# A change to a kernel

A Trainium2 kernel in raw Bass. Each change is traced through the code before it is run; then its result is given, and at the end why.

## The inputs

From the reference program:

~~~python
D_MODEL = 1024
BATCH = 1
SEQ = 512
DEPTH = 2
N_GROUPS = 4
GROUP = D_MODEL // N_GROUPS
CHUNK = 64
HGRN_HEADS = 4
GLA_HEADS = 4
GLA_KEY = GROUP // (2 * GLA_HEADS)
GLA_GATE_RANK = 16
GLA_GATE_NORM = 16.0
RWKV_HEADS = 4
RWKV_HEAD = GROUP // RWKV_HEADS
RWKV_DECAY_RANK = 64
RWKV_A_RANK = 64
RWKV_V_RANK = 32
RWKV_GATE_RANK = 160
RWKV_LNX_EPS = 64e-5
RET_HEADS = 4
RET_KEY = GROUP // RET_HEADS
ROPE_BASE = 10000.0
HGRN_COLS = (GROUP, GROUP, GROUP, GROUP)
GLA_COLS = (GLA_HEADS * GLA_KEY, GLA_HEADS * GLA_KEY, GROUP, GLA_GATE_RANK, GROUP)
RWKV_COLS = (GROUP, GROUP, GROUP, RWKV_DECAY_RANK, RWKV_A_RANK, RWKV_GATE_RANK)
RET_COLS = (GROUP, GROUP, GROUP, GROUP)
MIXER_COLS = (sum(HGRN_COLS), sum(GLA_COLS), sum(RWKV_COLS), sum(RET_COLS))
IN_COLS = sum(MIXER_COLS)
FFN_DENSE = 2816
N_EXPERTS = 8
TOP_K = 2
FFN_EXPERT = 1408
N_DENSE = (DEPTH + 1) // 2
N_MOE = DEPTH // 2
DN_ALPHA = (2.0 * DEPTH) ** 0.25
DN_BETA = (8.0 * DEPTH) ** -0.25
DEPTH_2 = 1
def setup_inputs(seed=0):
    out = dict(first_inputs(seed))
    for name, value in second_inputs(seed + 1).items():
        if name != "x":
            out[name + "_2"] = value
    return out
def setup_inputs(seed=0):
    import zlib
    import numpy as np
    out = dict(_drawn_inputs(seed))
    spreads = {}
    factors = {'hgrn_lb_logits': 2.89,
     'hgrn_norm_g': 21.505,
     'gla_gate_b': 3.937,
     'gla_norm_g': 18.705,
     'rwkv_w2': 3.565,
     'rwkv_a0': 3.14,
     'rwkv_k_k': 8.0,
     'rwkv_k_a': 5.276,
     'rwkv_r_k': 4.347,
     'rwkv_lnx_g': 28.781,
     'rwkv_lnx_b': 8.0,
     'rwkv_v0': 61.192,
     'conv_b_2': 2.984,
     'b_rg_2': 40.306,
     'b_ig_2': 22.272,
     'sinks_2': 4.179,
     'ffn2_post_g_2': 3.734,
     'rwkv_v1': 8.0,
     'rwkv_v2': 8.0}
    for name, (base, spread) in spreads.items():
        noise = np.random.default_rng([zlib.crc32(name.encode()), seed]).standard_normal(out[name].shape)
        drawn = base * np.exp(spread * noise) if base else spread * noise
        out[name] = jnp.asarray(drawn.astype(out[name].dtype))
    for name, factor in factors.items():
        out[name] = (out[name] * factor).astype(out[name].dtype)
    return out
~~~

## The kernel

This version passes the check below. Parts that the changes do not touch are left out, as marked.

~~~python
import numpy as np
import concourse.bass as bass
from concourse import mybir
F32 = mybir.dt.float32
I32 = mybir.dt.int32
U32 = mybir.dt.uint32
ACT = mybir.ActivationFunctionType
ALU = mybir.AluOpType
AX = mybir.AxisListType
P = 128
SEQ = 512
D = 1024
# ... lines 13 to 15 left out
GROUP = 256
NHEAD = 4
HD = 64
# ... lines 19 to 28 left out
HQ, HF, GQ, GK, RR, RK, RV, RWA, RG, RQ, RKK = 0, 2, 4, 5, 6, 8, 10, 12, 13, 15, 17
# ... lines 30 to 32 left out
IN_PIECES = [[(0, 256)], [(256, 256)], [(512, 256)], [(768, 256)], [(1024, 256)], [(1280, 256)], [(1552, 256)],
             [(1808, 256)], [(2064, 256)], [(2320, 256)], [(2576, 256)], [(2832, 32), (1536, 96)], [(2864, 256)], [(3120, 256)], [(3376, 256)], [(3632, 256)]]
IN_UNITS = [two_tiles(HQ), two_tiles(HF), [("T", 0, 0, 256)], [("T", 256, 0, 256)], two_tiles(GQ),
            [("T", 512, 0, 256)], [("T", 768, 0, 256)], two_tiles(RR), two_tiles(RK), two_tiles(RV),
# ... lines 37 to 42 left out
IN2_UNITS = [two_tiles(2 * i) for i in range(7)] + [[("T", 0, 0, 128)]]
OUT_PIECES = [[(256 * i, 256)] for i in range(4)]
OUT_UNITS = [[("T", 256 * i, 0, 256)] for i in range(4)]
QH = 8
PRE1, PRE_MIX, PRE2, G_OUT, CONV_W, CONV_B, B_RG, B_IG, LAM = 0, 8, 16, 24, 32, 48, 52, 56, 60
TOKW = 1536
PAR = {}
# ... lines 50 to 55 stand in the diff
HT0 = TOK0 + TT * TOKW
ARENA = 44672
WSP0 = 2 * DT * SEQ
assert TOK0 + TT * TOKW == SCR and WSP0 + PSPL * 2 * DT * PW <= FT0 - D and HT0 + PRAW * DT * PW <= ARENA
# ... lines 60 to 84 left out
NCF = sum(n for _, n in CF.values())
# ... lines 86 to 93 left out
class Signal:
    def __init__(self, nc, name):
        self.sem, self.base, self.sent = nc.alloc_semaphore(name), 0, 0
    def up(self, n=1, times=1):
        self.sent += n * times
        return self.sem, n
    def at(self, n):
        return self.sem, self.base + n
class Steps:
    def __init__(self, eng, count):
        self.eng, self.count = eng, count
    def __call__(self, ins):
        ins.then_inc(*self.count.up())
    def wait(self):
        self.eng.wait_ge(*self.count.at(self.count.sent))
    def link(self, ins):
        self(ins)
        self.wait()
# ... lines 112 to 117 stand in the diff
            off = self.placed if at is None else at + self.arena_at
            if at is None:
                self.placed += (n + 7) // 8 * 8
            return nc.alloc_sbuf_tensor_at(name, [P, n], dt, offset=base + 4 * off)[:, :]
# ... lines 122 to 124 left out
        self.PAR = place("par_sb", 2 * NPAR + 12)
        self.SM = place("small", P)
# ... lines 127 to 152 left out
    def sig(self, name):
        if name not in self.counts:
            self.counts[name] = Signal(self.nc, name)
        return self.counts[name]
    def close(self):
        for s in self.counts.values():
            s.base, s.sent = s.base + s.sent, 0
    def cf(self, name):
        a, n = CF[name]
        return self.CF[:, a:a + n]
    def par(self, l, name, i=0):
        a = PAR[name][0] + l * NPAR + i
        return self.PAR[:, a:a + 1]
    def bank(self, b, n=HALF):
        return self.PS[:, b * HALF:b * HALF + n]
    def first_units(self, gate, up, kind="ffn", n=2):
# ... lines 169 to 174 left out
    def stage_ffn(self, passes, gate_w, up_w, down_w):
        nc, H, XR, HID, TMP = self.nc, self.H, self.XR, self.HID, self.TMP
        GSPL, DSPL, GRAW, DRAW = self.GSPL, self.DSPL, self.GRAW, self.DRAW
# ... lines 178 to 182 left out
        G, N = passes * FU, passes * 2 * FU
# ... lines 184 to 332 left out
    def ft(self, i, n=1):
        return self.A[:, FT0 + i * SEQ:FT0 + (i + n) * SEQ]
    def tok(self, col, n=GROUP):
        return self.area(TOK0, TT, TOKW)[:, :, col:col + n]
    def stage_load(self, ahead):
        nc, ap = self.nc, self.ap
        loaded = self.sig("inputs_loaded")
        with nc.Block() as block:
            @block.sync
            def _(sp):
                sp.dma_start(self.H, ap["x"][0].rearrange("(t p) d -> p t d", p=P)).then_inc(*loaded.up(16))
                sp.dma_start(self.CF[:, :], ap["const_f"]).then_inc(*loaded.up(16))
                sp.dma_start(self.PAR[:, 0:2 * NPAR], ap["par"]).then_inc(*loaded.up(16))
# ... lines 346 to 350 left out
            def _(act):
                for n in ("gate_up_hi_ready", "down_hi_ready", "silu_done", "hidden_hi_ready", "scatter_matrix_ready", "tokens_hi_ready", "outputs_hi_ready"):
# ... lines 353 to 358 stand in the diff
            def _(pe):
                for n in ("gate_up_products", "down_products", "pick_turned", "gathered", "scattered"):
                    pe.sem_inc(*self.sig("moe_" + n).up(8))
        self.close()
    def stage_to_feature(self, src, dst, scale=None, src_factor=None, split=None, ahead=None):
        nc, PS = self.nc, self.PS
        turned, moved, parts, read = self.sig("turned_to_feature"), self.sig("feature_tile_copied"), self.sig("feature_tile_split"), self.sig("source_scaled")
        ident = self.cf("ident")
        with nc.Block() as block:
            @block.sync
            def _(sp):
                if ahead is not None:
                    ahead(sp)
            @block.tensor
            def _(pe):
                for k in range(DT):
                    for t in range(TT):
                        mm = nc.tensor.transpose(PS[:, k * HALF + t * P:k * HALF + (t + 1) * P], src[:, t, k * P:(k + 1) * P], ident)
                    mm.then_inc(*turned.up())
            @block.scalar
            def _(act):
                for k in range(DT):
                    act.wait_ge(*turned.at(k + 1))
                    if split is not None:
                        nc.scalar.activation(split[:, 0, k, :], self.bank(k), ACT.Copy, scale=1.0 if scale is None else scale(k)).then_inc(*parts.up())
                    elif k % 2 == 0:
                        nc.scalar.activation(dst[:, k, :], self.bank(k), ACT.Copy, scale=1.0 if scale is None else scale(k)).then_inc(*moved.up())
            @block.vector
            def _(dve):
                for k in range(DT):
# ... lines 389 to 392 left out
                    elif k % 2 == 1:
# ... lines 394 to 396 left out
                        else:
                            nc.vector.tensor_scalar(dst[:, k, :], self.bank(k), scale(k), None, ALU.mult).then_inc(*moved.up())
# ... lines 399 to 402 left out
        self.close()
    def load_piece(self, sp, w, pieces, raw_at, p):
        width, at = sum(n for _, n in pieces[p]), 0
        raw = self.area(raw_at, PRAW, DT * PW)[:, p % PRAW, 0:DT * width].rearrange("p (k c) -> p k c", k=DT)
        for c, n in pieces[p]:
            sp.dma_start(raw[:, :, at:at + n], w[:, c:c + n].rearrange("(k p) c -> p k c", p=P)).then_inc(*self.sig(f"w_piece_loaded{p % PRAW}").up(16))
# ... lines 409 to 415 stand in the diff
        copied = [self.sig("projection_copied_act"), self.sig("projection_copied_dve")]
# ... lines 417 to 424 stand in the diff
            def _(sp):
                for p in range(PRAW, len(pieces)):
                    sp.wait_ge(*hi.at(p - PRAW + 1))
                    sp.wait_ge(*lo.at(p - PRAW + 1))
# ... lines 429 to 436 stand in the diff
                    kind, _, c, n = u
                    if j == 0 or flat[j - 1][0] != p:
# ... lines 439 to 445 stand in the diff
                        for k in range(part * per, (part + 1) * per):
                            first, last = k == part * per, k == (part + 1) * per - 1
                            if kind == "F":
# ... lines 449 to 457 left out
                    if j + 1 == len(flat) or flat[j + 1][0] != p:
                        pe.wait_ge(*done.at(j + 1))
                        pe.sem_inc(*used.up())
            @block.scalar
            def _(act):
                j = 0
                for p in range(len(pieces) + 1):
                    if p < len(pieces):
                        act.wait_ge(*loaded[p % PRAW].at(dmas(p)))
                        if p >= PSPL:
# ... lines 468 to 477 stand in the diff
                for p in range(len(pieces) + 1):
                    if p < len(pieces):
                        dve.wait_ge(*hi.at(p + 1))
# ... lines 481 to 498 stand in the diff
        step = self.sig("dve_steps")
        q, f = self.ft(HQ, 2), self.ft(HF, 2)
        lb, om = SM[:, 64:66], SM[:, 66:68]
        a0, a1 = PAR["lb0"][0] + l * NPAR, PAR["lb1"][0] + l * NPAR
# ... lines 503 to 527 left out
    def stage_gla_gates(self, l, g, x):
        nc, ap = self.nc, self.ap
        loaded, mm_done, x_ready, log_done, step = (self.sig(n) for n in (
# ... lines 531 to 533 left out
        astep = self.sig("act_steps")
        with nc.Block() as block:
            @block.sync
            def _(sp):
                sp.dma_start(w2, ap["gla_gate_w2"][l]).then_inc(*loaded.up(16))
            @block.tensor
            def _(pe):
                pe.wait_ge(*loaded.at(16))
                nc.tensor.matmul(self.bank(0), w2, self.ft(LOW)[GLR_ROW:GLR_ROW + 16, :], start=True, stop=True).then_inc(*mm_done.up())
# ... lines 543 to 554 left out
            def _(act):
                s = Steps(act, astep)
                act.wait_ge(*x_ready.at(1))
                s.link(nc.scalar.activation(g, x, ACT.Abs))
                s.link(nc.scalar.activation(g, g, ACT.Exp, scale=-1.0))
                nc.scalar.activation(g, g, ACT.Ln, bias=1.0).then_inc(*log_done.up())
# ... lines 561 to 569 left out
        step, astep, diff, exps, qk, mms, taken, cleared, bare, sums = (self.sig(n) for n in (
            "dve_steps", "act_steps", "decay_difference", "decay_factor", "decayed_qk_ready", "score_products", "scores_taken", "scores_cleared",
            "bare_queries_ready", "decay_sums"))
# ... lines 573 to 652 left out
    def stage_state(self, S, Qc, KD, DEC, V, T, kd, O, KT, Z):
        nc, PS = self.nc, self.PS
        turned, kt_ready, out_mm, z_mm, z_ready, o_ready, step = (self.sig(n) for n in (
            "key_turned", "key_token_major_ready", "chunk_output_products", "state_products", "state_ready", "chunk_output_ready", "dve_steps"))
        hpt = P // kd
        N = hpt * HD
        s_v = S.rearrange("p (n i) -> p n i", i=P)
        with nc.Block() as block:
# ... lines 661 to 683 left out
            def _(dve):
# ... lines 685 to 687 left out
                for c in range(TT - 1):
                    dve.wait_ge(*z_mm.at(c + 1))
                    z = Z[:, c, :].rearrange("p (j n) -> p j n", n=N)
                    own = (self.HSUM if kd == HD else self.GMASK).unsqueeze(1).broadcast_to([P, T, N])
# ... lines 692 to 701 left out
            def _(act):
                for c in range(TT):
                    act.wait_ge(*out_mm.at(c + 1))
                    nc.scalar.activation(O[:, c, :], self.bank(4 + c, GROUP), ACT.Copy).then_inc(*o_ready.up())
        self.close()
    def stage_head_norm(self, O, SQ, gate, out, eps, center=False, gain=None, bias=None, bonus=None, silu_gate=True):
        nc, SM = self.nc, self.SM
        step, var_ready, root_ready, gate_ready = self.sig("dve_steps"), self.sig("head_variance_ready"), self.sig("head_root_ready"), self.sig("head_gate_ready")
        N = TT * NHEAD
# ... lines 711 to 715 left out
        with nc.Block() as block:
# ... lines 717 to 740 left out
            def _(act):
                if silu_gate:
                    nc.scalar.activation(gate, gate, ACT.Silu).then_inc(*gate_ready.up())
                act.wait_ge(*var_ready.at(1))
                nc.scalar.activation(var, var, ACT.Sqrt).then_inc(*root_ready.up())
# ... lines 746 to 768 stand in the diff
                for i, x in enumerate((q, k)):
                    for j in range(2):
                        mm = nc.tensor.matmul(self.bank(2 * i + j), self.SWAP, x[:, j * SEQ:(j + 1) * SEQ], start=True, stop=True)
                mm.then_inc(*swapped.up())
                pe.wait_ge(*rotated.at(1))
                for c in range(TT):
                    for h in range(NHEAD):
# ... lines 776 to 802 stand in the diff
                    s.link(nc.vector.tensor_tensor(t3(x), t3(x), bc(cs), ALU.mult))
                    if i == 0:
                        s.link(nc.vector.tensor_tensor(x, x, tmp, ALU.add))
                s.link(nc.vector.tensor_tensor(k, k, tmp, ALU.add))
                nc.vector.tensor_scalar(k, k, HD ** -0.5, None, ALU.mult).then_inc(*rotated.up())
                dve.wait_ge(*rotated.at(1))
# ... lines 809 to 820 left out
    RW_AT, RW_BT, RW_KT, RW_VT = 4096, 5120, 6144, 7168
    RW_M, RW_MAK, RW_MRB, RW_MRK = 8192, 10240, 12288, 14336
    RW_T, RW_U, RW_X, RW_PT = 16384, 18432, FT0, FT0 + 2048
    RW_SMALL = HT0 + DT * SEQ
    RW_Z = 20480
    RW_C, RW_LR, RW_KK, RW_G, RW_T1, RW_T2 = (TOK0 + 1024 * i for i in range(6))
# ... lines 827 to 837 stand in the diff
        g2a, g2b = self.area(self.RW_T + 256, 256), self.area(self.RW_T + 512, 256)
# ... lines 839 to 847 left out
        with nc.Block() as block:
# ... lines 849 to 856 left out
                    sp.dma_start(v2, ap["rwkv_v2"][l - 1]).then_inc(*loaded.up(16))
# ... lines 858 to 871 stand in the diff
                nc.vector.tensor_tensor(t1, kk, kk, ALU.mult).then_inc(*kk_sq.up())
                s.link(nc.vector.memset(rst, 1.0))
                s.link(nc.vector.memset(chunk(rst)[:, :, 0:1], 0.0))
                dve.wait_ge(*gates.at(4))
# ... lines 876 to 879 left out
                nc.vector.tensor_tensor(t2, c, t2, ALU.subtract).then_inc(*cum_ready.up())
# ... lines 881 to 903 left out
                dve.wait_ge(*exps.at(3))
# ... lines 905 to 909 left out
                for j in range(2):
                    s(nc.vector.scalar_tensor_tensor(two(r)[j], two(r)[j], self.par(l, "r_k", j), two(k)[j], ALU.mult, ALU.mult))
# ... lines 912 to 918 stand in the diff
                act.wait_ge(*mms.at(1))
                for j in range(2):
                    nc.scalar.activation(two(t2)[j], self.bank(j), ACT.Sigmoid, bias=self.par(l, "w0", j)).then_inc(*gates.up())
                for j in range(2):
                    nc.scalar.activation(two(a)[j], self.bank(2 + j), ACT.Sigmoid, bias=self.par(l, "a0", j)).then_inc(*gates.up())
                s(nc.scalar.activation(gt, PS[:, 4 * HALF:6 * HALF], ACT.Copy))
                if l > 0:
                    act.wait_ge(*v_mm.at(2))
                    for j in range(2):
                        nc.scalar.activation(two(At)[j], self.bank(2 + j), ACT.Sigmoid, bias=self.par(l, "v0", j)).then_inc(*v_cp.up())
# ... lines 929 to 936 left out
            def _(pe):
# ... lines 938 to 951 left out
                if l > 0:
                    pe.wait_ge(*gates.at(4))
                    for j in range(2):
                        mm = nc.tensor.matmul(self.bank(0)[0:32, :], v1[:, j, :], two(v)[j], start=j == 0, stop=j == 1)
                    mm.then_inc(*v_mm.up())
                    pe.wait_ge(*v_cp.at(1))
                    for j in range(2):
                        mm = nc.tensor.matmul(self.bank(2 + j), v2[:, j * P:(j + 1) * P], t32, start=True, stop=True)
                    mm.then_inc(*v_mm.up())
        self.close()
# ... lines 962 to 968 stand in the diff
        pairs = [(Bt, Am, self.RW_M, STRICT), (Kt, Am, self.RW_MAK, STRICT), (Bt, Rm, self.RW_MRB, INCL), (Kt, Rm, self.RW_MRK, INCL)]
        turns = [(At, self.RW_AT), (Bt, self.RW_BT), (Kt, self.RW_KT), (v, self.RW_VT)]
        n3 = lambda x: x.rearrange("p (n i) -> p n i", i=P)
        bonus = self.area(self.RW_SMALL + 16, 16)
        with nc.Block() as block:
            @block.gpsimd
            def _(pool):
                for i, o in enumerate((self.RW_M, self.RW_MAK, self.RW_MRB, self.RW_MRK)):
                    nc.gpsimd.memset(self.area(o, 2048), 0.0).then_inc(*cleared.up())
            @block.tensor
            def _(pe):
# ... lines 980 to 987 left out
                def turn(i):
                    for c in range(TT):
                        for j in range(2):
                            o = 2048 + i % 2 * 1024 + c * GROUP + j * P
                            mm = nc.tensor.transpose(PS[:, o:o + P], turns[i][0][:, j * SEQ + c * P:j * SEQ + (c + 1) * P], self.cf("ident"))
                    mm.then_inc(*turned.up())
# ... lines 994 to 1010 left out
            def _(dve):
                for x, src in ((Am, At), (Rm, Rt)):
                    for i in range(2):
                        own, other = slice(i * HD, (i + 1) * HD), slice((1 - i) * HD, (2 - i) * HD)
# ... lines 1015 to 1021 left out
                U = n3(self.area(self.RW_U, 2048))
# ... lines 1023 to 1026 left out
            def _(act):
                for i, (_, o) in enumerate(turns):
                    act.wait_ge(*turned.at(i + 1))
                    nc.scalar.activation(self.area(o, 1024), PS[:, 2048 + i % 2 * 1024:3072 + i % 2 * 1024], ACT.Copy).then_inc(*copied.up())
                act.wait_ge(*turned.at(5))
                nc.scalar.activation(bonus, PS[:, 2048:2064], ACT.Copy).then_inc(*copied.up())
        self.close()
    def stage_rwkv_solve(self):
# ... lines 1035 to 1037 left out
        M, T, U, X = (self.area(o, NHEAD, TT, P) for o in (self.RW_M, self.RW_T, self.RW_U, self.RW_X))
# ... lines 1039 to 1064 left out
            def _(act):
                for l in range(1, LEVELS):
                    for h in range(NHEAD):
                        act.wait_ge(*x_mm.at((l - 1) * NHEAD + h + 1))
                        nc.scalar.activation(X[:, h, :, :], b3(h), ACT.Copy).then_inc(*x_ready.up())
# ... lines 1070 to 1083 left out
    def stage_rwkv_scan(self):
        nc, PS = self.nc, self.PS
        pre_mm, y_ready, p_ready, u0_mm, u0_ready, sa_mm, sa_ready, z_mm, z_ready, o_mm, o_ready, step = (self.sig(n) for n in (
            "rwkv_precomputed", "rwkv_y_ready", "rwkv_p_ready", "rwkv_u0_products", "rwkv_u0_ready", "rwkv_sa_products", "rwkv_sa_ready",
            "state_products", "state_ready", "chunk_output_products", "chunk_output_ready", "dve_steps"))
        U = self.area(self.RW_U, NHEAD, TT, P)
# ... lines 1090 to 1095 left out
        rows = lambda h: slice((h % 2) * HD, (h % 2) * HD + HD)
# ... lines 1097 to 1164 left out
            def _(act):
                act.wait_ge(*pre_mm.at(1))
                nc.scalar.activation(PT, PS[:, 1024:2048], ACT.Copy).then_inc(*p_ready.up())
                for c in range(TT):
                    act.wait_ge(*o_mm.at(c + 1))
                    nc.scalar.activation(O[:, c, :], self.bank(c, GROUP), ACT.Copy).then_inc(*o_ready.up())
# ... lines 1171 to 1175 left out
        self.stage_stream(w, OUT_PIECES, OUT_UNITS, FT0, copy_out, engines=1)
# ... lines 1177 to 1180 left out
        loaded, var_ready, root_ready, step, normed = (self.sig(n) for n in ("gain_rows_loaded", "variance_ready", "root_ready", "dve_steps", "rows_normed"))
        with nc.Block() as block:
            @block.sync
            def _(sp):
                sp.dma_start(G, row_g.partition_broadcast(P)).then_inc(*loaded.up(16))
                sp.dma_start(Bb, row_b.partition_broadcast(P)).then_inc(*loaded.up(16))
# ... lines 1187 to 1205 left out
            def _(act):
                act.wait_ge(*var_ready.at(1))
                nc.scalar.activation(rs, rs, ACT.Sqrt).then_inc(*root_ready.up())
        self.close()
    def stage_router(self, router):
        nc, SM = self.nc, self.SM
# ... lines 1212 to 1214 left out
        gates = SM[:, 0:32].rearrange("p (t e) -> p t e", e=8)
        loaded, mms, centred, exped, step = (self.sig(n) for n in ("router_loaded", "router_products", "router_centred", "router_exped", "dve_steps"))
# ... lines 1217 to 1219 left out
            def _(sp):
                sp.dma_start(rw, router.rearrange("(k p) e -> p k e", p=P)).then_inc(*loaded.up(16))
            @block.tensor
            def _(pe):
                pe.wait_ge(*loaded.at(16))
                for t in range(TT):
                    for k in range(DT):
                        mm = nc.tensor.matmul(self.PS[:, t * 8:(t + 1) * 8], self.HT[:, k, t * P:(t + 1) * P], rw[:, k, :], start=k == 0, stop=k == DT - 1)
                mm.then_inc(*mms.up())
# ... lines 1229 to 1255 left out
            def _(act):
                act.wait_ge(*centred.at(1))
                nc.scalar.activation(pr, lg, ACT.Exp).then_inc(*exped.up())
        self.close()
    def block_one(self):
# ... lines 1261 to 1267 left out
        row = lambda i: self.area(FT0 - 1024 + i * GROUP, GROUP)
        pieces_in = lambda l: self.first_pieces(ap["w_in"][l], IN_PIECES, HT0)
        self.stage_load(pieces_in(0))
# ... lines 1271 to 1277 stand in the diff
            self.stage_head_norm(O, SQ, self.tok(256), ygrp(0), RMS_EPS, gain=row(0))
            self.stage_gla_gates(l, g1, x1)
            self.stage_decay_scores(self.ft(GQ), self.ft(GK), g1, 1, 32, S, Qc[:, 0:SEQ], KD[:, 0:SEQ], DEC[:, 0:4], 0)
            self.stage_state(S, Qc, KD, DEC, self.tok(512), 1, 32, O, KT[:, 0:SEQ].rearrange("p (c n) -> p c n", n=P), Z)
            self.stage_head_norm(O, SQ, self.tok(768), ygrp(1), RMS_EPS, gain=row(1))
            self.stage_retention_scores(S, Qc, KD, DEC, 0)
            self.stage_state(S, Qc, KD, DEC, self.tok(1024), 2, HD, O, KT.rearrange("p (c n) -> p c n", n=GROUP), Z)
# ... lines 1285 to 1307 left out
            self.stage_layer_norm(rows[l * 5 + 2], rows[l * 5 + 3])
            if l == 0:
                self.stage_to_feature(self.H, None, split=self.XR, ahead=pieces_in(1))
    def stage_slots(self, ahead):
        nc, H, HR, SM = self.nc, self.H, self.HR, self.SM
        sel, selc, tri, ones = self.area(SLOT_TMP, TT, 8), self.area(SLOT_TMP + 32, TT, 8), self.area(SLOT_TMP + 64, P), self.area(SLOT_TMP + 192, P)
# ... lines 1314 to 1320 stand in the diff
            def _(sp):
                sp.dma_start(self.IOTA, self.ap["slot_iota"].partition_broadcast(P)).then_inc(*iota_in.up(16))
                ahead(sp)
                sp.wait_ge(*iota_in.at(16))
            @block.scalar
            def _(act):
                nc.scalar.activation(HR[:, 0], H, ACT.Copy).then_inc(*rounded.up())
# ... lines 1328 to 1352 left out
            def _(pe):
                pe.wait_ge(*ready.at(1))
                flat = lambda x: x.rearrange("p t e -> p (t e)")
                nc.tensor.matmul(self.bank(0, 32), tri, flat(sel), start=True, stop=False)
                nc.tensor.matmul(self.bank(0, 32), ones, flat(selc), start=False, stop=True)
                nc.tensor.matmul(self.bank(1, 8), ones, tot, start=True, stop=True).then_inc(*mms.up())
        self.close()
    def stage_moe(self, gate_w, up_w, down_w):
        nc, H, HR, HID, TMP, XE, PSEL, PT, YE = self.nc, self.H, self.HR, self.HIDS, self.TMP, self.XE, self.PSEL, self.PT, self.YE
        GSPL, DSPL, GRAW, DRAW, SM = self.GSPL, self.DSPL, self.GRAW, self.DRAW, self.SM
        N, E, DU = CAP, N_EXPERTS, 2 * FU
        gates = SM[:, 0:32].rearrange("p (t e) -> p t e", e=8)
# ... lines 1365 to 1376 left out
        def before(f, L):
# ... lines 1378 to 1625 left out
        loaded, copied = self.sig("inputs_loaded"), self.sig("residual_added")
        with nc.Block() as block:
            @block.sync
            def _(sp):
                sp.dma_start(self.PAR[:, 0:64], ap["par2"]).then_inc(*loaded.up(16))
                sp.wait_ge(*loaded.at(16))
            @block.vector
            def _(dve):
                nc.vector.tensor_copy(self.X2, self.H).then_inc(*copied.up())
        self.close()
    def root_mean_square(self, dve, s, x, junk, ss, n, eps, var_ready, root_ready, factor=1.0):
# ... lines 1637 to 1644 left out
    def norm_factor(self, dve, s, ss, sums, var_ready, root_ready, nth, factor=1.0):
# ... lines 1646 to 1658 left out
        step, sums, var_ready, root_ready, factor_ready, normed = (self.sig(n) for n in (
            "dve_steps", "squares_summed", "variance_ready", "root_ready", "norm_factor_ready", "rows_normed"))
# ... lines 1661 to 1671 left out
            def _(dve):
                s = Steps(dve, step)
                self.norm_factor(dve, s, ss, sums, var_ready, root_ready, 1)
                dve.sem_inc(*factor_ready.up())
                for t in (0, 2):
                    s(nc.vector.tensor_scalar(H[:, t, :], X2[:, t, :], ss[:, t:t + 1], None, ALU.mult))
        self.close()
    def stage_post_norm(self, row, factor, last=False):
        nc, H, X2, out = self.nc, self.H, self.X2, self.ap["out"]
        ss, ss2, G, junk = self.SM[:, 64:68], self.SM[:, 68:72], self.area(0, D), self.area(4096, TT, D)
        step, sums, var_ready, root_ready, factor_ready, added, scaled, normed, loaded, stored = (self.sig(n) for n in (
# ... lines 1683 to 1686 left out
            def _(sp):
                sp.dma_start(G, row.partition_broadcast(P)).then_inc(*loaded.up(16))
                if last:
                    for t in range(TT):
                        sp.wait_ge(*added.at(t + 1))
                        sp.dma_start(out[0, t * P:(t + 1) * P, :], X2[:, t, :]).then_inc(*stored.up(16))
                    sp.wait_ge(*stored.at(16 * TT))
# ... lines 1694 to 1726 left out
        self.close()
    def stage_lru(self, YT, rl):
        nc, ap, PS = self.nc, self.ap, self.PS
        x, gate = (self.ft(i, 4).rearrange("p (j t) -> p j t", t=SEQ) for i in (L2X, L2G))
        xc, r, ig, th, u, h = (self.area(o, 4, SEQ) for o in (0, 2048, 4096, 6144, 8192, 12288))
        Wr, Wi = self.area(10240, 4, P), self.area(10752, 4, P)
# ... lines 1733 to 1739 stand in the diff
            def _(pool):
                for w in (Wr, Wi):
                    nc.gpsimd.memset(w, 0.0).then_inc(*zeroed.up())
            @block.sync
            def _(sp):
                sp.wait_ge(*zeroed.at(2))
                for w, name in ((Wr, "w_rg_2"), (Wi, "w_ig_2")):
                    src = ap[name][0].rearrange("(j b) i o -> b i j o", b=2)
                    for b in range(2):
                        a = slice(b * HD, (b + 1) * HD)
                        sp.dma_start(w[a, :, a], src[b]).then_inc(*loaded.up(16))
# ... lines 1751 to 1826 left out
    def stage_attention(self, YT, ra):
        nc, ap, PS = self.nc, self.ap, self.PS
        q, k = self.ft(L2Q, 4), self.ft(L2K, 2)
# ... lines 1830 to 1833 left out
        MA, snk = self.area(18432, 256), self.area(18688, QH)
        mx, dn = ([self.area(o + HG * i, HG) for i in range(2)] for o in (18696, 18704))
# ... lines 1836 to 1842 stand in the diff
        turned_at = 3 * 1024
        with nc.Block() as block:
            @block.sync
            def _(sp):
                sp.dma_start(MA, ap["window"]).then_inc(*loaded.up(16))
                sp.dma_start(snk, ap["rows"][13, 0:QH].partition_broadcast(P)).then_inc(*loaded.up(16))
# ... lines 1849 to 1941 left out
    def out_two(self, w, rl, ra):
        nc = self.nc
        def copy_out(engine, u, t, b):
            y, n = self.H[:, t, u[1]:u[1] + u[3]], u[3]
            step = self.sig("dve_steps")
            nc.vector.tensor_scalar(y, self.bank(b, n), rl[:, t:t + 1], None, ALU.mult).then_inc(*step.up())
            nc.vector.wait_ge(*step.at(step.sent))
            return nc.vector.scalar_tensor_tensor(y, self.bank(b)[:, n:2 * n], ra[:, t:t + 1], y, ALU.mult, ALU.add)
# ... lines 1950 to 1956 stand in the diff
                ahead(sp)
            @block.scalar
            def _(act):
                for k in range(DT):
                    nc.scalar.activation(XR[:, 0, k, :], x[:, k, :], ACT.Copy).then_inc(*rounded.up())
            @block.vector
            def _(dve):
                for k in range(DT):
                    dve.wait_ge(*rounded.at(k + 1))
                    nc.vector.tensor_tensor(XR[:, 1, k, :], x[:, k, :], XR[:, 0, k, :].bitcast(F32), ALU.subtract).then_inc(*rest.up())
        self.close()
    def block_two(self):
# ... lines 1969 to 1971 left out
        rows = ap["rows"]
# ... lines 1973 to 1983 left out
        self.stage_to_feature(H, None, scale=col(PRE_MIX), split=self.XR, ahead=self.first_pieces(ap["w_in_2"][0], IN2_PIECES, HT0))
# ... lines 1985 to 1991 left out
def shape_constants():
    ar = np.arange(P)
    j, i = ar[:, None], ar[None, :]
    cf = np.zeros((P, NCF), np.float32)
# ... lines 1996 to 2036 left out
    par = []
# ... lines 2038 to 2042 left out
    rows = []
# ... lines 2044 to 2075 left out
~~~

## The check

Each version is built for the chip and then run in the instruction-level simulator with its race detector on. The run must end, and the outputs must be finite and agree with the reference within bounds. A version can fail by a data race, a semaphore race, a deadlock, NaN or inf, wrong values, a read of memory that it has not written, or a refusal by the build. The simulator fills memory that was never written with NaN and refuses most reads of bytes that still belong to an earlier tile.

## Change 1, to the kernel above

~~~diff
--- before.py
+++ after.py
@@ -50,6 +50,8 @@
 for _name, _n in (("lb0", 2), ("lb1", 2), ("gate_b", 1), ("mu", 9), ("w0", 2), ("a0", 2), ("k_k", 2), ("k_a", 2), ("r_k", 2), ("v0", 2)):
     PAR[_name] = (sum(n for _, n in PAR.values()), _n)
 NPAR = sum(n for _, n in PAR.values())
+OWN_MU = 96
+ROT0 = 20480
 SCR = 38912
 FT0 = 23040
 TOK0 = FT0 + NFT * SEQ
@@ -112,6 +114,7 @@
 class Kernel:
     def __init__(self, nc, ap):
         self.nc, self.ap, self.counts = nc, ap, {}
+        self.rotary = nc.dram_tensor("rotary", (2, P, SEQ), F32, kind="Internal").ap()
         base = (nc.sbuf_base + 31) // 32 * 32
         self.placed = 0
         def place(name, n, at=None, dt=F32):
@@ -353,6 +356,10 @@
                     act.sem_inc(*self.sig("moe_" + n).up(8))
             @block.vector
             def _(dve):
+                dve.wait_ge(*loaded.at(80))
+                for l in range(2):
+                    a = PAR["mu"][0] + l * NPAR
+                    nc.vector.tensor_scalar(self.SM[:, OWN_MU + 9 * l:OWN_MU + 9 * l + 9], self.PAR[:, a:a + 9], -1.0, 1.0, ALU.mult, ALU.add).then_inc(*self.sig("dve_steps").up())
                 for n in ("gate_up_lo_ready", "down_lo_ready", "hidden_product_done", "hidden_lo_ready", "sum_done", "pick_ready", "part_sums_ready", "tokens_lo_ready", "outputs_lo_ready"):
                     dve.sem_inc(*self.sig("moe_" + n).up(8))
             @block.tensor
@@ -409,7 +416,7 @@
             at += n
     def first_pieces(self, w, pieces, raw_at):
         return lambda sp: [self.load_piece(sp, w, pieces, raw_at, p) for p in range(PRAW)]
-    def stage_stream(self, w, pieces, units, raw_at, copy_out, parts=1, engines=2, row=None):
+    def stage_stream(self, w, pieces, units, raw_at, copy_out, parts=1, engines=2, row=None, shift=None, beside=None):
         nc, XR, WSPL = self.nc, self.XR, self.WSPL
         loaded = [self.sig(f"w_piece_loaded{r}") for r in range(PRAW)]
         hi, lo, used, done, row_loaded = (self.sig(n) for n in ("w_piece_hi_ready", "w_piece_lo_ready", "w_piece_used", "projection_products", "gain_rows_loaded"))
@@ -417,8 +424,11 @@
         raw = self.area(raw_at, PRAW, DT * PW)
         width = [sum(n for _, n in p) for p in pieces]
         flat = [(p, u, t) for p, us in enumerate(units) for u in us for t in (range(TT) if u[0] == "T" else [0])]
-        turn = lambda j: j % 2 if engines == 2 else 1
-        nth = lambda j: j // 2 + 1 if engines == 2 else j + 1
+        shifted = [shift is not None and shift(u) is not None for _, u, _ in flat]
+        turns = [1 if engines == 1 or shifted[j] else j % 2 for j in range(len(flat))]
+        turn = lambda j: turns[j]
+        nth = lambda j: turns[:j + 1].count(turns[j])
+        scaled = self.sig("projection_own_part_ready")
         dmas = lambda p: 16 * sum(len(x) for x in pieces[p % PRAW + PRAW:p + 1:PRAW])
         with nc.Block() as block:
             @block.sync
@@ -429,8 +439,12 @@
                     self.load_piece(sp, w, pieces, raw_at, p)
                     if p == PRAW and row is not None:
                         sp.dma_start(self.area(FT0 - D, D), row.partition_broadcast(P)).then_inc(*row_loaded.up(16))
+                    if beside is not None:
+                        beside(sp, p)
                 if row is not None:
                     sp.wait_ge(*row_loaded.at(16))
+                if beside is not None:
+                    beside(sp, None)
             @block.tensor
             def _(pe):
                 for j, (p, u, t) in enumerate(flat):
@@ -439,7 +453,7 @@
                         pe.wait_ge(*hi.at(p + 1))
                         pe.wait_ge(*lo.at(p + 1))
                     if j >= 8:
-                        pe.wait_ge(*copied[turn(j)].at(nth(j - 8)))
+                        pe.wait_ge(*copied[turn(j - 8)].at(nth(j - 8)))
                     ws = [WSPL[p % PSPL][:, s, 0:DT * width[p]].rearrange("p (k c) -> p k c", k=DT)[:, :, c:c + n] for s in range(2)]
                     for part in range(parts):
                         per = DT // parts
@@ -468,10 +482,16 @@
                             act.wait_ge(*used.at(p - PSPL + 1))
                         nc.scalar.activation(WSPL[p % PSPL][:, 0, 0:DT * width[p]], raw[:, p % PRAW, 0:DT * width[p]], ACT.Copy).then_inc(*hi.up())
                     while j < len(flat) and flat[j][0] < p:
-                        if turn(j) == 0:
+                        if shifted[j]:
+                            act.wait_ge(*done.at(j + 1))
+                            out, _, own = shift(flat[j][1])
+                            nc.scalar.activation(out, self.bank(j % 8), ACT.Copy, scale=own).then_inc(*scaled.up())
+                        elif turn(j) == 0:
                             act.wait_ge(*done.at(j + 1))
                             copy_out(0, flat[j][1], flat[j][2], j % 8).then_inc(*copied[0].up())
                         j += 1
+                    if beside is not None:
+                        beside(act, p)
             @block.vector
             def _(dve):
                 j = 0
@@ -481,18 +501,72 @@
                         nc.vector.tensor_tensor(WSPL[p % PSPL][:, 1, 0:DT * width[p]], raw[:, p % PRAW, 0:DT * width[p]],
                                                 WSPL[p % PSPL][:, 0, 0:DT * width[p]].bitcast(F32), ALU.subtract).then_inc(*lo.up())
                     while j < len(flat) and flat[j][0] < p:
-                        if turn(j) == 1:
+                        if shifted[j]:
+                            dve.wait_ge(*scaled.at(sum(shifted[:j + 1])))
+                            out, before, _ = shift(flat[j][1])
+                            nc.vector.scalar_tensor_tensor(out[:, 1:SEQ], self.bank(j % 8)[:, 0:SEQ - 1], before, out[:, 1:SEQ], ALU.mult, ALU.add).then_inc(*copied[1].up())
+                        elif turn(j) == 1:
                             dve.wait_ge(*done.at(j + 1))
                             copy_out(1, flat[j][1], flat[j][2], j % 8).then_inc(*copied[1].up())
                         j += 1
-        self.close()
-    def project(self, w, pieces, units, row, ft, tok):
+                    if beside is not None:
+                        beside(dve, p)
+        self.close()
+    def project(self, w, pieces, units, row, ft, tok, l=None, beside=None):
         nc = self.nc
         def copy_out(engine, u, t, b):
             kind, where, _, n = u
             out, src = (tok(where, n)[:, t, :], self.bank(b, n)) if kind == "T" else (ft(where)[0:n, :], self.bank(b)[0:n, :])
             return nc.vector.tensor_copy(out, src) if engine else nc.scalar.activation(out, src, ACT.Copy)
-        self.stage_stream(w, pieces, units, HT0, copy_out, row=row)
+        def shift(u):
+            i = u[1] - RR
+            if l is None or u[0] == "T" or not 0 <= i < 9:
+                return None
+            return ft(u[1]), self.par(l, "mu", i), self.SM[:, OWN_MU + 9 * l + i:OWN_MU + 9 * l + i + 1]
+        self.stage_stream(w, pieces, units, HT0, copy_out, row=row, shift=shift, beside=beside)
+    def rotary_beside(self):
+        nc, ap = self.nc, self.ap
+        ang, n1, x = (self.area(ROT0 + SEQ * i, SEQ) for i in range(3))
+        pos = n1.bitcast(I32)
+        loaded, step, angles, trig, stored = (self.sig(n) for n in ("positions_loaded", "dve_steps", "angles_ready", "sines_ready", "rotary_stored"))
+        MAGIC = 12582912.0
+        C1, C2 = 6.28125, 0.0019350051879882812
+        C3 = float(2.0 * np.pi - C1 - C2)
+        LIM = 3.1415925
+        def turn(dve, turn):
+            s = Steps(dve, step)
+            s.link(nc.vector.tensor_scalar(n1, ang, 1.0 / (2.0 * np.pi), turn, ALU.mult, ALU.add))
+            s.link(nc.vector.tensor_scalar(n1, n1, MAGIC, None, ALU.add))
+            s.link(nc.vector.tensor_scalar(n1, n1, MAGIC, None, ALU.subtract))
+            s.link(nc.vector.scalar_tensor_tensor(x, n1, -C1, ang, ALU.mult, ALU.add))
+            s.link(nc.vector.scalar_tensor_tensor(x, n1, -C2, x, ALU.mult, ALU.add))
+            s.link(nc.vector.scalar_tensor_tensor(x, n1, -C3, x, ALU.mult, ALU.add))
+            s.link(nc.vector.tensor_scalar(x, x, turn * 2.0 * np.pi, None, ALU.add))
+            nc.vector.tensor_scalar(x, x, LIM, -LIM, ALU.min, ALU.max).then_inc(*angles.up())
+        def beside(eng, p):
+            if eng is nc.sync:
+                if p == 2:
+                    nc.sync.dma_start(pos, ap["positions"][0].partition_broadcast(P)).then_inc(*loaded.up(16))
+                if p in (8, 13):
+                    i = p // 13
+                    nc.sync.wait_ge(*trig.at(i + 1))
+                    nc.sync.dma_start(self.rotary[i], x).then_inc(*stored.up(16))
+                if p is None:
+                    nc.sync.wait_ge(*stored.at(32))
+            elif eng is nc.scalar:
+                if p in (5, 11):
+                    nc.scalar.wait_ge(*angles.at(p // 11 + 1))
+                    nc.scalar.activation(x, x, ACT.Sin).then_inc(*trig.up())
+            elif p == 3:
+                s = Steps(nc.vector, step)
+                nc.vector.wait_ge(*loaded.at(16))
+                s.link(nc.vector.tensor_copy(ang, pos))
+                s.link(nc.vector.tensor_scalar(ang, ang, self.cf("invf"), None, ALU.mult))
+                turn(nc.vector, 0.0)
+            elif p == 9:
+                nc.vector.wait_ge(*stored.at(16))
+                turn(nc.vector, 0.25)
+        return beside
     def stage_hgrn_gates(self, l, k):
         nc, SM = self.nc, self.SM
         sig_done, f_done, lb_ready, act_done = self.sig("hgrn_sigmoid_done"), self.sig("hgrn_f_done"), self.sig("hgrn_lb_step"), self.sig("hgrn_log_done")
@@ -746,23 +820,19 @@
         self.close()
     def stage_retention_scores(self, S, Qc, KD, DEC, base):
         nc, ap, PS = self.nc, self.ap, self.PS
-        loaded, step, asteps, swapped, rotated, mms, angles, trig = (self.sig(n) for n in (
-            "retention_tables_loaded", "dve_steps", "act_steps", "rotary_swapped", "rotary_ready", "score_products", "angles_ready", "sines_ready"))
+        loaded, step, swapped, rotated, mms = (self.sig(n) for n in (
+            "retention_tables_loaded", "dve_steps", "rotary_swapped", "rotary_ready", "score_products"))
         q, k = self.ft(RQ, 2), self.ft(RKK, 2)
-        pos = self.area(base, SEQ).bitcast(I32)
-        ang, n1, sn, cs = (self.area(base + SEQ * i, SEQ) for i in (1, 2, 3, 4))
+        sn, cs = self.area(base + SEQ * 3, SEQ), self.area(base + SEQ * 4, SEQ)
         tab = self.area(base + SEQ * 5, NRET)
         tmp = self.area(base + SEQ * 5 + 1088, 2 * SEQ)
-        MAGIC = 12582912.0
-        C1, C2 = 6.28125, 0.0019350051879882812
-        C3 = float(2.0 * np.pi - C1 - C2)
-        LIM = 3.1415925
         t3 = lambda x: x.rearrange("p (a t) -> p a t", t=SEQ)
         bc = lambda x: x.unsqueeze(1).broadcast_to([P, 2, SEQ])
         with nc.Block() as block:
             @block.sync
             def _(sp):
-                sp.dma_start(pos, ap["positions"][0].partition_broadcast(P)).then_inc(*loaded.up(16))
+                sp.dma_start(sn, self.rotary[0]).then_inc(*loaded.up(16))
+                sp.dma_start(cs, self.rotary[1]).then_inc(*loaded.up(16))
                 sp.dma_start(tab, ap["ret_c"]).then_inc(*loaded.up(16))
             @block.tensor
             def _(pe):
@@ -776,27 +846,10 @@
                         r, col = (h % 2) * HD, (h // 2) * SEQ + c * P
                         mm = nc.tensor.matmul(self.bank(4 + h)[:, c * P:(c + 1) * P], k[r:r + HD, col:col + P], q[r:r + HD, col:col + P], start=True, stop=True)
                 mm.then_inc(*mms.up())
-            @block.scalar
-            def _(act):
-                for i, x in enumerate((sn, cs)):
-                    act.wait_ge(*angles.at(i + 1))
-                    nc.scalar.activation(x, x, ACT.Sin).then_inc(*trig.up())
             @block.vector
             def _(dve):
                 s = Steps(dve, step)
-                dve.wait_ge(*loaded.at(32))
-                s.link(nc.vector.tensor_copy(ang, pos))
-                s.link(nc.vector.tensor_scalar(ang, ang, self.cf("invf"), None, ALU.mult))
-                for i, (x, turn) in enumerate(((sn, 0.0), (cs, 0.25))):
-                    s.link(nc.vector.tensor_scalar(n1, ang, 1.0 / (2.0 * np.pi), turn, ALU.mult, ALU.add))
-                    s.link(nc.vector.tensor_scalar(n1, n1, MAGIC, None, ALU.add))
-                    s.link(nc.vector.tensor_scalar(n1, n1, MAGIC, None, ALU.subtract))
-                    s.link(nc.vector.scalar_tensor_tensor(x, n1, -C1, ang, ALU.mult, ALU.add))
-                    s.link(nc.vector.scalar_tensor_tensor(x, n1, -C2, x, ALU.mult, ALU.add))
-                    s.link(nc.vector.scalar_tensor_tensor(x, n1, -C3, x, ALU.mult, ALU.add))
-                    s.link(nc.vector.tensor_scalar(x, x, turn * 2.0 * np.pi, None, ALU.add))
-                    nc.vector.tensor_scalar(x, x, LIM, -LIM, ALU.min, ALU.max).then_inc(*angles.up())
-                dve.wait_ge(*trig.at(2))
+                dve.wait_ge(*loaded.at(48))
                 dve.wait_ge(*swapped.at(1))
                 for i, x in enumerate((q, k)):
                     s.link(nc.vector.tensor_tensor(t3(tmp), t3(PS[:, 2 * i * HALF:(2 * i + 2) * HALF]), bc(sn), ALU.mult))
@@ -827,11 +880,9 @@
     RW_O, RW_U0 = FT0 + 15 * SEQ, FT0 + 17 * SEQ
     def stage_rwkv_gates(self, l):
         nc, ap, PS = self.nc, self.ap, self.PS
-        loaded, step, astep, shifted, lowrank, mms, gates, v_mm, v_cp, kk_sq, kk_sum, kk_root, root, cum_ready, exps = (self.sig(n) for n in (
-            "rwkv_weights_loaded", "dve_steps", "act_steps", "rwkv_shifted", "rwkv_low_rank_ready", "rwkv_gate_products", "rwkv_gates_ready",
+        loaded, step, astep, lowrank, mms, gates, v_mm, v_cp, kk_sq, kk_sum, kk_root, root, cum_ready, exps = (self.sig(n) for n in (
+            "rwkv_weights_loaded", "dve_steps", "act_steps", "rwkv_low_rank_ready", "rwkv_gate_products", "rwkv_gates_ready",
             "rwkv_value_products", "rwkv_value_step", "rwkv_kk_squares", "rwkv_kk_sums", "rwkv_kk_clamped", "rwkv_kk_norm", "decay_sums", "rwkv_decay_factors"))
-        X = self.ft(RR, 9).rearrange("p (n t) -> p n t", t=SEQ)
-        Dd = self.area(8192, 9, SEQ)
         r, k, v = self.ft(RR, 2), self.ft(RK, 2), self.ft(RV, 2)
         wa, g0, g1 = self.ft(RWA), self.ft(RG), self.ft(LOW)[0:32, :]
         w2a2 = self.area(self.RW_T, 256)
@@ -858,14 +909,6 @@
             @block.vector
             def _(dve):
                 s = Steps(dve, step)
-                s(nc.vector.tensor_tensor(Dd[:, 0:8, 1:SEQ], X[:, 0:8, 0:SEQ - 1], X[:, 0:8, 1:SEQ], ALU.subtract))
-                s(nc.vector.tensor_tensor(Dd[0:32, 8, 1:SEQ], X[0:32, 8, 0:SEQ - 1], X[0:32, 8, 1:SEQ], ALU.subtract))
-                s(nc.vector.tensor_scalar(Dd[:, 0:8, 0:1], X[:, 0:8, 0:1], -1.0, None, ALU.mult))
-                s.link(nc.vector.tensor_scalar(Dd[0:32, 8, 0:1], X[0:32, 8, 0:1], -1.0, None, ALU.mult))
-                for j in range(9):
-                    n = 32 if j == 8 else P
-                    nc.vector.scalar_tensor_tensor(X[0:n, j, :], Dd[0:n, j, :], self.par(l, "mu", j)[0:n, :], X[0:n, j, :], ALU.mult, ALU.add).then_inc(*shifted.up())
-                dve.wait_ge(*shifted.at(9))
                 for j in range(2):
                     s(nc.vector.tensor_scalar(two(kk)[j], two(k)[j], self.par(l, "k_k", j), None, ALU.mult))
                 s.wait()
@@ -912,7 +955,6 @@
             @block.scalar
             def _(act):
                 s = Steps(act, astep)
-                act.wait_ge(*shifted.at(9))
                 nc.scalar.activation(wa[0:64, :], wa[0:64, :], ACT.Tanh).then_inc(*lowrank.up())
                 nc.scalar.activation(g0, g0, ACT.Sigmoid).then_inc(*lowrank.up())
                 nc.scalar.activation(g1, g1, ACT.Sigmoid).then_inc(*lowrank.up())
@@ -962,7 +1004,7 @@
     def stage_rwkv_scores(self, l):
         nc, PS = self.nc, self.PS
         heads_ready, mms, taken, turned, copied, step, cleared = (self.sig(n) for n in (
-            "rwkv_heads_apart", "score_products", "scores_taken", "rwkv_turned", "rwkv_token_major_ready", "dve_steps", "scores_cleared"))
+            "rwkv_heads_apart", "score_products", "scores_taken", "turned_to_feature", "rwkv_token_major_ready", "dve_steps", "scores_cleared"))
         At, Bt, Rt, Kt = (self.area(o, 1024) for o in (self.RW_A, self.RW_B, self.RW_R, self.RW_K))
         v, r = self.ft(RV, 2), self.ft(RR, 2)
         Am, Rm = self.area(self.RW_T1, 2, 1024), self.area(self.RW_C, 2, 1024)
@@ -1271,7 +1313,7 @@
         self.stage_to_feature(self.H, None, split=self.XR)
         for l in range(2):
             rows = ap["rows"]
-            self.project(ap["w_in"][l], IN_PIECES, IN_UNITS, rows[l * 5 + 4], self.ft, self.tok)
+            self.project(ap["w_in"][l], IN_PIECES, IN_UNITS, rows[l * 5 + 4], self.ft, self.tok, l=l, beside=self.rotary_beside() if l == 0 else None)
             self.stage_hgrn_gates(l, kf)
             self.stage_decay_scores(self.ft(HQ, 2), kf, self.ft(HF, 2), 2, HD, S, Qc, KD, DEC, 0)
             self.stage_state(S, Qc, KD, DEC, self.tok(0), 2, HD, O, KT.rearrange("p (c n) -> p c n", n=GROUP), Z)
@@ -1314,7 +1356,7 @@
         tot, mx, nb = self.area(SLOT_TMP + 320, 8), self.area(SLOT_TMP + 328, 1), self.area(SLOT_TMP + 329, 1)
         gates = SM[:, 0:32].rearrange("p (t e) -> p t e", e=8)
         SVW = self.SVW
-        step, rounded, ready, mms, iota_in = (self.sig(n) for n in ("dve_steps", "tokens_rounded", "slot_inputs_ready", "slot_products", "slot_iota_loaded"))
+        step, rounded, ready, mms, iota_in = (self.sig(n) for n in ("dve_steps", "feature_tile_split", "slot_inputs_ready", "slot_products", "slot_iota_loaded"))
         FAR = -4096.0
         with nc.Block() as block:
             @block.sync
@@ -1733,7 +1775,7 @@
         ls, l1, ones = self.area(11264, 4), self.area(11268, 4), self.area(11272, 1)
         zeroed, loaded, step, astep, conv_ready, mms, gates, lam_ready, logits, th_ready, var_ready, root_ready, gelu_ready, sq_ready, sum_mm = (self.sig(n) for n in (
             "lru_weights_zeroed", "mixer_tables_loaded", "dve_steps", "act_steps", "lru_conv_ready", "lru_gate_products", "lru_gates_ready",
-            "lru_lambda_ready", "lru_log_a_ready", "lru_tanh_ready", "lru_square_ready", "root_ready", "lru_gelu_ready", "lru_squares_ready", "lru_square_sums"))
+            "lru_lambda_ready", "lru_log_a_ready", "lru_tanh_ready", "variance_ready", "root_ready", "lru_gelu_ready", "lru_squares_ready", "lru_square_sums"))
         col = lambda base, j: self.PAR[:, base + j:base + j + 1]
         with nc.Block() as block:
             @block.gpsimd
@@ -1836,7 +1878,7 @@
         O, SQ = self.area(18944, TT, 512), self.area(12288, TT, 512)
         loaded, step, mms, p_in, p_out, turned, pt_ready, o_mm, o_ready, var_ready, root_ready, y_mm, y_ready = (self.sig(n) for n in (
             "mixer_tables_loaded", "dve_steps", "score_products", "softmax_centred", "softmax_exped", "probabilities_turned", "probabilities_ready",
-            "chunk_output_products", "chunk_output_ready", "variance_ready", "root_ready", "attention_turned", "attention_feature_ready"))
+            "chunk_output_products", "chunk_output_ready", "variance_ready", "root_ready", "turned_to_feature", "feature_tile_copied"))
         slot = lambda h: 2 * (h % 2) + h // 2
         w0 = lambda u: P if u < 2 else 0
         sc = lambda u: PS[:, 1024 * (u % 3):1024 * (u % 3) + 1024]
@@ -1950,7 +1992,7 @@
         self.stage_stream(w, OUT_PIECES, OUT_UNITS, FT0, copy_out, parts=2, engines=1)
     def stage_split(self, x, ahead):
         nc, XR = self.nc, self.XR
-        rounded, rest = self.sig("x_rounded"), self.sig("x_rest_ready")
+        rounded, rest = self.sig("feature_tile_split"), self.sig("feature_tile_copied")
         with nc.Block() as block:
             @block.sync
             def _(sp):
~~~

### Trace

1. The hunks in order.
   - Constants: `OWN_MU = 96`, `ROT0 = 20480`.
   - `__init__`: DRAM tensor `rotary`, (2, 128, 512).
   - `stage_load`: DVE waits `loaded.at(80)` and writes 1 - mu to `SM` columns 96 to 113.
   - `stage_stream`: `shift` and `beside`, per-unit `turns`, semaphore `projection_own_part_ready`.
   - `project`: builds `shift`. `rotary_beside`: sine and cosine made during the layer 0 projection.
   - `stage_retention_scores`: tables loaded by DMA; the sine work and the ACT block removed.
   - `stage_rwkv_gates`: the token shift, with semaphore `shifted`, removed.
   - `stage_rwkv_scores`, `stage_slots`, `stage_lru`, `stage_attention`, `stage_split`: semaphores renamed to existing names.

2. `rotary` space: does ROT0 overlap the weight splits? `WSP0 = 2 * DT * SEQ` is 8192, and each split takes 2*8*256 = 4096 columns. The assert bounds the end by `FT0 - D` = 22016, so PSPL is at most 3, ending at 20480. `ang`, `n1`, `x` cover 20480 to 22016, and the gain row starts at 22016. They touch without overlapping. `HT0` is 38912, so the raw pieces are elsewhere; ARENA 44672 allows PRAW up to 2. The stage uses 16 pieces.

3. `stage_load`: is 80 the true total? Three DMAs of 16 are printed (48), and lines 346 to 350 are left out. The call passes `ahead`, and the last hidden line must be the scalar decorator; two more table loads, the `ahead` call and a wait would give 80, but this cannot be confirmed. Each DMA adds 16 only when its data has landed, as the Trainium skill's DMA page states of the full increment, so a wait for the full total covers PAR. The input is fp32 SBUF, the output fp32 SBUF, both immediates: legal on DVE. SM has 128 columns and 114 are needed. The printed users take 0:32 and 64:72. The head-norm and layer-norm column choices are left out, so survival of columns 105 to 113 through layer 0 rests on unseen lines.

4. Shift arithmetic. The old form was X + mu*(X[t-1] - X), and (1 - mu)*X at t = 0. The new form has ACT write `own`*X over 512 columns, then DVE writes `out[:, 1:SEQ]` as mu*bank[0:511] + out[1:512]. Column 0 stays (1 - mu)*X. The two agree, since the bank still holds the unscaled products.

   Tile 14, the ninth, mixes 32 RWKV rows with GLA rows from `(1536, 96)`. The old code limited mu to 32 rows there; the new code uses all 128. If the padding rows of mu are zero, own is 1, before is 0, and the GLA rows are unchanged. The packing of `par` is left out. The range `0 <= i < 9` covers tiles 6 to 14 exactly; RQ at 15 is outside, and GQ 4 and GK 5 are below.

5. Bank ordering for shifted units. ACT waits `done.at(j + 1)`, reads the bank, increments `scaled`. DVE waits `scaled.at(sum(shifted[:j + 1]))`, reads the same bank and increments `copied[1]`. For the first shifted unit the value is 1, for the ninth 9. ACT alone increments `scaled`, in order. So ACT and DVE never meet in one bank for a unit, and the PE reuse waits `copied[turn(j - 8)].at(nth(j - 8))`. With `turns` no longer periodic, j - 8 may belong to another engine than j; the changed line uses the turn of j - 8, and `nth` counts earlier entries of that engine. Both engines walk `flat` in order, so the counts match. The second operand of the DVE op is SBUF, so only one input is from PSUM, which the Trainium skill's PSUM page requires.

6. Does the new DVE dependence on ACT make a cycle? In pass p ACT first issues `hi` of p, then scales pieces below p. DVE in pass p waits `hi.at(p + 1)`, does `lo`, then copies pieces below p. Thus its `scaled` waits are met by ACT in the same pass. ACT's `used.at(p - PSPL + 1)` concerns a piece whose PE waits on older copies, which both engines make in earlier passes. No cycle follows. With `engines=1` every turn is 1, and `nth(j)` is j + 1 as before.

7. `beside` on its schedule, with sync passes 2 to 15, others 0 to 16.
   - Sync pass 2 loads positions into `n1`; DVE pass 3 waits 16, copies to `ang`, links, then overwrites `n1`.
   - The first angle sets `angles` to 1; ACT pass 5 waits 1, does Sin, `trig` 1.
   - Sync pass 8 waits `trig` 1 and stores; `8 // 13` is 0. Piece 8 was loaded before that wait, and ACT pass 5 needs only pieces through 5.
   - DVE pass 9 waits `stored` 16 before writing `x` again. It needs piece 9, loaded by sync pass 9 after the store is issued.
   - ACT pass 11 waits `angles` 2; sync pass 13 waits `trig` 2, stores entry 1; the final call waits 32.

   No wait depends on a later item of its own chain. Each dependent DVE step uses `link`, which supplies the semaphore that a same-engine read-after-write needs by the skill's DVE page. The dispatch `eng is nc.sync` assumes that the block hands out the same engine objects; the kernel already mixes `act` with `nc.scalar`, and nothing printed contradicts it.

8. Retention: who writes `sn` and `cs`? Both are filled from `self.rotary`, stored and waited in layer 0's projection, and layer 1 reads the same tensor. Three DMAs make 48, and DVE waits 48 before reading, replacing the old 32 plus `trig.at(2)`. The base 0 area offsets 1536 and 2048 are unchanged. The deleted names `ang`, `n1`, `asteps` show no later use in printed lines.

9. RWKV gates: the removed waits on `shifted` protected tiles that the previous projection now finishes. DVE reads k; ACT does Tanh and Sigmoid in place on `wa`, `g0`, `g1`, which the printed DVE lines do not touch. Nothing printed still reads `Dd` or `X`.

10. Renamed semaphores: can two producers meet? `close()` rebases each count after the stage's block, and every rename is within one stage. `stage_split` gives `feature_tile_split` to ACT and `feature_tile_copied` to DVE; attention has `turned_to_feature` and `chunk_output_ready` apart. `variance_ready` in the LRU stage stands beside `root_ready`, a different name. Eight names vanish and three arrive, so the semaphore supply is eased. These close.

11. Weighing: no printed line yields a fault. The riskiest new access is the DVE read of a bank that ACT has just read, closed by `dve.wait_ge(*scaled.at(sum(shifted[:j + 1])))`; reuse of `x` is closed by `nc.vector.wait_ge(*stored.at(16))`. The residue is unseen: the total of 80, SM columns from 96, and the mu padding. The forecast is a pass.

Verdict before the run: it passes the check (chance of passing: 77 in 100).

### Result

The version passed the check. It also gave the right result on a Trainium2 chip.

## Why change 1 passed

A near version deadlocked:

~~~text
DeadlockException: Deadlock detected!
simulate(): machine quiescent with 48 timeline(s) still parked — deadlock:
  core 0 I-1111: parked on SemWait { wait: SyncWait { sync_type: semaphore, id: 138, ant_name: Some("projection_copied_act"), wait_mode: sem_ge_imm, wait_value: Some(14), wait_reg: None }, receive_overhead_ns: 29 }
  core 0 I-1128: par
~~~

From that version to this one:

~~~diff
--- before.py
+++ after.py
@@ -454,5 +454,5 @@
                         pe.wait_ge(*lo.at(p + 1))
                     if j >= 8:
-                        pe.wait_ge(*copied[turn(j)].at(nth(j - 8)))
+                        pe.wait_ge(*copied[turn(j - 8)].at(nth(j - 8)))
                     ws = [WSPL[p % PSPL][:, s, 0:DT * width[p]].rearrange("p (k c) -> p k c", k=DT)[:, :, c:c + n] for s in range(2)]
                     for part in range(parts):
~~~

In this stage the bank of unit `j` was last used by unit `j - 8`, so the PE must wait on the engine that emptied that unit. The old `turn` was periodic (`j % 2`), so `turn(j)` equalled `turn(j - 8)`. The new `turns` puts every shifted unit on DVE, and that equality fails. The line that keeps it right is `pe.wait_ge(*copied[turn(j - 8)].at(nth(j - 8)))`: counter and count now belong to the same engine.

The near version took the counter from `turn(j)`. Counting `flat` from the printed units, the shifted ones begin at `j = 22`. With nine in a row (the last are in left-out lines) they end at 30. Unit 32 is then ACT's, while unit 24 is DVE's fourteenth: 11 odd units below 22, plus 22, 23 and 24. The wait becomes `projection_copied_act` at 14, the parked value. ACT has emptied only 11 units by then (0 to 20, even); its twelfth is unit 32 itself, which cannot start. The message names no unit, so unit 32 is likely.

The same wrong pairing stands at unit 22: it would wait for DVE's eighth copy (unit 15) while ACT's unit 14 filled its bank.

The deciding rule comes from the code; the message confirms the counter and value.

The trace in hindsight. The forecast was right. Step 5 decided it: it saw that with `turns` no longer periodic "j - 8 may belong to another engine than j", and closed it with the changed wait. Step 11 ranked the `scaled` wait as the riskiest place, while the near version broke at the wait closed in step 5. Steps 3, 4 and 8 rested partly on left-out lines: the total of 80, `SM` columns 96 to 113, the packing of `mu`, later uses of deleted names. Step 7 also assumed the engine objects are identical. The pass, and the right result on the chip, settle these as sound for this test's inputs.

To carry over. When a change makes the assignment of units to copying engines irregular, check that each bank-reuse wait takes both its counter and its count from the unit that last held the bank. Work it by hand where the assignment leaves and rejoins the regular pattern.
